# A change to a kernel

A Trainium2 kernel in raw Bass. Each change is traced through the code before it is run; then its result is given, and at the end why.

## The inputs

From the reference program:

~~~python
D_MODEL = 1024
BATCH = 1
SEQ = 512
DEPTH = 2
HEAD_DIM = 64
ROPE_DIMS = HEAD_DIM // 4
ROPE_THETA = 500000.0
Q_BLOCK = 128
CONV_W = 3
CONV_WIDTH = 512
DIFF_HEADS = 4
DIFF_V_DIM = 2 * HEAD_DIM
NSA_HEADS = 8
NSA_GROUPS = 2
NSA_HPG = NSA_HEADS // NSA_GROUPS
CMP_BLOCK = 32
CMP_STRIDE = 16
SEL_BLOCK = 64
SEL_TOPK = 16
N_LOCAL_SEL = 2
WINDOW = 512
PHI_HIDDEN = 128
BRANCH_WIDTH = 512
N_BRANCHES = 3
D_FF = 2816
ALPHA = (2 * DEPTH) ** 0.25
BETA = (8 * DEPTH) ** -0.25
LN_EPS = 1e-5
NEG = -1e30
BIG = 1e30
COL_SIZES = (CONV_WIDTH, CONV_WIDTH, CONV_WIDTH,
             DIFF_HEADS * 2 * HEAD_DIM, DIFF_HEADS * 2 * HEAD_DIM, DIFF_HEADS * DIFF_V_DIM,
             NSA_HEADS * HEAD_DIM, 6 * NSA_GROUPS * HEAD_DIM, N_BRANCHES * NSA_HEADS,
             N_BRANCHES * D_MODEL)
D_IN = sum(COL_SIZES)
SPLIT_POINTS = tuple(int(c) for c in np.cumsum(COL_SIZES)[:-1])
N_MIXERS = 2
N_A_LAYERS = (DEPTH + 1) // 2
N_B_LAYERS = DEPTH // 2
RMS_EPS = 1e-6
def setup_inputs(seed=0):
    out = dict(first_inputs(seed))
    for name, value in second_inputs(seed + 1).items():
        if name != "x":
            out[name + "_2"] = value
    return out
def setup_inputs(seed=0):
    import zlib
    import numpy as np
    out = dict(_drawn_inputs(seed))
    spreads = {}
    factors = {'diff_lambda': 2.957,
     'diff_subln': 6.569,
     'ffn_conv_b': 3.234,
     'a_gate_b_2': 8.0,
     'b_w1_2': 8.0,
     'b_w2_2': 8.0,
     'b_a0_2': 3.055,
     'b_a1_2': 3.023,
     'b_a2_2': 3.154,
     'b_gn_b_2': 8.0,
     'nsa_cmp_pos': 4.416,
     'a_conv_b_2': 3.256,
     'a_b_out_2': 3.48}
    for name, (base, spread) in spreads.items():
        noise = np.random.default_rng([zlib.crc32(name.encode()), seed]).standard_normal(out[name].shape)
        drawn = base * np.exp(spread * noise) if base else spread * noise
        out[name] = __import__('jax').numpy.asarray(drawn.astype(out[name].dtype))
    for name, factor in factors.items():
        out[name] = (out[name] * factor).astype(out[name].dtype)
    return out
~~~

## The kernel

This version passes the check below. Parts that the changes do not touch are left out, as marked.

~~~python
import concourse.bass as bass
from concourse import mybir
from concourse.alu_op_type import AluOpType as ALU
from contextlib import ExitStack
import math
import numpy as np
F32 = mybir.dt.float32
F32R = mybir.dt.float32r
ACT = mybir.ActivationFunctionType
AXX = mybir.AxisListType.X
P = 128
S = 512
D = 1024
KT = D // P
ST = S // P
DEPTH = 2
# ... lines 17 to 22 left out
NCMP = (S - CMP_BLOCK) // CMP_STRIDE + 1
# ... lines 24 to 29 left out
RING = 4
# ... lines 31 to 41 left out
CPL = B_DOWN + C_DOWN
# ... lines 43 to 60 left out
for _name, _n in (("ident", P), ("lane", P), ("maskneg", P), ("mean", P), ("cmask", ST * NCMP),
                  ("cvalid", ST * NCMP), ("cos", S), ("sin", S), ("eps", 1)):
# ... lines 63 to 73 left out
RC = S // P
QU = 4
CH = 64
NC = S // CH
# ... lines 78 to 80 left out
C_LRU_IN, C_LRU_GATE, C_LRU_OUT = 16, 4, 8
C_RKV, C_LORA, C_RWO = 24, 4, 8
C_MQ, C_MK, C_MV, C_MO = 8, 8, 8, 8
HALF = F2T // 2
C_HUP, C_HDN = HALF, 2 * KT
B_MV1 = C_MV // 2 + C_MQ
B_MO = C_MV + C_MQ
B_MFF = B_MO + C_MO
C_TAIL = B_MFF + 2 * (C_HUP + C_HDN)
B_LRU = DEPTH * CPL
B_K0 = B_LRU + C_LRU_IN + C_LRU_GATE
B_LRU_OUT = B_K0 + C_MK
B_TAIL0 = B_LRU_OUT + C_LRU_OUT
B_K1 = B_TAIL0 + C_TAIL
B_RWKV = B_K1 + C_MK
B_LORA = B_RWKV + RING
B_V = B_RWKV + KT + C_LORA
B_R = B_V + KT
# ... lines 99 to 112 stand in the diff
for _name, _n in (("ln", 2 * 6 * KT), ("mem_norm", KT), ("conv_w", 4 * KT), ("conv_b", KT), ("b_in", 2 * KT),
                  ("gate_b", 2 * KT), ("lam", KT), ("b_out", KT), ("mu", 6 * KT), ("w0", KT), ("a0", KT), ("k_k", KT),
                  ("k_a", KT), ("r_k", KT), ("gn_g", KT), ("gn_b", KT), ("rms_eps", 1), ("gn_eps", 1)):
# ... lines 116 to 120 left out
for _name, _n in (("mask1", 2 * CH), ("mask2", 2 * CH), ("upper", SUB), ("lower", SUB), ("reset", S), ("ones", P), ("sel", NHR + 30)):
# ... lines 122 to 152 left out
def build(nc, a, out, stop=None):
    ctx = ExitStack()
    with ctx:
# ... lines 156 to 159 left out
        ps = ctx.enter_context(nc.psum_tensor("ps", [P, 8, 512], F32))
# ... lines 161 to 166 left out
        sb("arena", [P, ARENA, S])
        def over(name, first, n, dt=F32):
            return nc.alloc_sbuf_tensor_at(name, [P, n, S], dt, offset=arena_base + first * S * 4)[:]
        ring, RL = both("ring", [P, RING, CHUNK])
        RHF, RH = both("rounded", [P, RING, CHUNK])
        X, XL = over("X", 0, KT), over("X_lo", 0, KT, F32R)
        AH = over("source_hi", 8, KT, F32R)
        XH, XHF = AH, AH.bitcast(F32)
# ... lines 175 to 182 left out
        def tiles(*parts):
# ... lines 184 to 188 left out
        YH = tiles(over("Y_hi_a", 28, 4, F32R), over("Y_hi", 16, 8, F32R))
        YLs = tiles(over("Y_lo_a", 44, 4, F32R), over("Y_lo_b", 24, 4, F32R), over("Y_lo_c", 36, 4, F32R))
        RS = sb("RS", [P, S])
        G0 = tiles(over("G0_a", 68, 5), over("G0_b", 53, 3))
        GATES = G0 + tiles(over("G1_a", 64, 4), over("G1_b", 32, 4), over("G2_a", 48, 4), over("G2_b", 40, 2), over("G2_c", 52, 1)) + [RS[:]]
        M, ML = G0, tiles(over("M_lo_a", 68, 5, F32R), over("M_lo_b", 53, 3, F32R))
        MR = tiles(over("M_hi", 56, KT, F32R))
# ... lines 196 to 199 left out
        N, NL = over("N", 56, KT), over("N_lo", 56, KT, F32R)
# ... lines 201 to 230 left out
        used = sem("used")
        x_in = [sem(f"x_in{h}") for h in range(4)]
# ... lines 233 to 280 left out
        MIXED = sb("MIXED", [P, KT, S])
# ... lines 282 to 293 left out
        VSGF = VSG[:].rearrange("p t n -> p (t n)")
        CSF = CS[:].rearrange("p t h n -> p (t h n)")
        cos0 = CCOL["cos"][0]
# ... lines 297 to 302 stand in the diff
        TURNING = [t.rearrange("p n s -> p (n s)").rearrange("p (l i c x) -> p l i c x", l=2, i=2, c=NC)
                   for t in (Y[:, 0:KT, :], Z[:, 8:16, :], Z[:, 16:24, :], YL[:, 0:KT, :])]
        def by_pair(t, swapped):
# ... lines 306 to 319 left out
        DIAG = [t.rearrange("p (e n t) -> p e n t", e=2, n=KT)[:, e]
                for t in (VSGF[:, 0:S], VSGF[:, S:2 * S], LEF[:, 0:S], LEF[:, S:2 * S]) for e in range(2)]
# ... lines 322 to 371 left out
        OUT_AT = {i: at for at, i in enumerate((2, 4, 6, 8, 10, 12))}
        FACTOR_AT = {i: at for at, i in enumerate((2, 4, 6, 7, 8, 10, 12))}
        IN_AT = {i: at for at, i in enumerate((0, 3, 5, 9, 11))}
        TOKENS = [slice(h * S // 2, h * S // 2 + S // 2) for h in range(2)]
# ... lines 376 to 386 left out
        lru_in = sem("lru_in")
# ... lines 388 to 397 left out
        src_hi, src_lo = sem("src_hi"), sem("src_lo")
# ... lines 399 to 401 left out
        mix = sem("mix")
# ... lines 403 to 411 left out
            "kp",
            "y", "yc", "center", "sq", "var", "root", "yn", "yt", "out", "hi", "s")}
# ... lines 414 to 419 stand in the diff
            for j in range(RING):
                sp.dma_start(ring[:, j, :], a["weights"][j]).then_inc(landed[j], 16)
                if j == 0:
                    for h in range(KT // 2):
                        two = slice(2 * h, 2 * h + 2)
                        sp.dma_start(X[:, two, :], a["x"][:, two, :]).then_inc(x_in[h], 16)
            sp.dma_start(CST[:], a["cst"]).then_inc(cst_in, 16)
            sp.dma_start(PAR2[:], a["par2"]).then_inc(par2_in, 16)
            def quads(first, end):
                with sp.Fori(first, end) as q:
                    for j in range(RING):
                        sp.wait_ge(used, q * RING + (j + 1 - RING))
                        sp.dma_start(ring[:, j, :], a["weights"][bass.ds(q * RING + j, 1)]
                                     .rearrange("a p c -> (a p) c")).then_inc(landed[j], 16)
            quads(1, B_RWO // RING)
            sp.wait_ge(rw["diag"], 2 * NC * 16)
            sp.wait_ge(rw["back"], 32)
            for c in range(NC):
# ... lines 438 to 443 stand in the diff
                for part in range(4):
                    cols = slice(part * D // 4, part * D // 4 + D // 4)
                    if j or part:
                        sp.wait_ge(rw["back"], 32 + (3 * j + part) * 16)
                    done = landed[j] if part == 3 else rw["back"]
                    sp.dma_start(ring[:, j, cols], a["weights"][B_RWO + j][:, cols]).then_inc(done, 16)
            quads(B_RWO // RING + 1, N_CHUNKS // RING)
            for h in range(2):
                for i, n in enumerate((0, 4)):
                    sp.wait_ge(xr2, 6 * KT + 2 * h + i + 1)
                    sp.dma_start(out[:, n:n + 2, TOKENS[h]], X[:, n:n + 2, TOKENS[h]]).then_inc(out_done, 16)
            sp.wait_ge(out_done, 2 * KT // 2 * 16)
        @block.tensor
        def _(pe):
            mm = nc.tensor.matmul
            def arrived(quad, j):
                pe.wait_ge(landed[j], quad * 16 + 16)
# ... lines 461 to 464 left out
            def warm(bank, n, t=CST):
                for _ in range(n):
                    mm(ps[:, bank, :], cst("mean"), t[:, 0:S], start=True, stop=True)
            def tile(t, k):
                return t[k] if isinstance(t, list) else t[:, k, :]
            def w(j, k):
                return ring[:, j, k * P:k * P + P]
# ... lines 472 to 480 left out
            def high_first(split, bank, hi, lo, rounded, at, ready, base, step=1, banks_free=None, lanes=RING - 1, lag=1):
# ... lines 482 to 501 left out
                for j in range(lanes, RING):
                    if banks_free is not None:
                        pe.wait_ge(banks_free[0], banks_free[1] + (j + 1))
                    product(split + j, j, bank + j, hi, lo)
            def first_quad(split, bank, hi, lo, ready, base, step=1, banks_free=None, lanes=RING - 1, before=None, skewed=False, late=None):
# ... lines 507 to 531 left out
                for j in range(lanes, RING):
                    if banks_free is not None:
                        pe.wait_ge(banks_free[0], banks_free[1] + (j + 1))
                    product(split + j, j, bank + j, hi, lo)
            def product(split, j, bank, hi, lo, between={}):
                for k in range(KT):
                    weights_at(split, j, k)
                    if k in between:
                        between[k]()
                    ins = three(ps[:, bank, :], wh(j, k), wl(j, k), tile(hi, k), tile(lo, k), k == 0, k == KT - 1)
                ins.then_inc(used, 1)
            def tokens(split, j, part, n, bank=0):
                pe.wait_ge(w_lo, split + 1)
                for t in range(ST):
                    for e in range(2):
                        k, c = 2 * part + e, slice(t * P, t * P + P)
                        ins = three(ps[:, bank + t, 0:n], XH[:, k, c], XL[:, k, c], RH[:, j, e * 512:e * 512 + n],
                                    RL[:, j, e * 512:e * 512 + n], k == 0, k == KT - 1)
                ins.then_inc(used, 1)
            def shift(l, i):
                pe.wait_ge((x1pre, x2pre)[i], l * RING + RING + 1)
                mm(ps[:, 4, :], cst("mean"), X[:, 0, :], start=True, stop=True).then_inc(ln["sums"], 1)
# ... lines 554 to 573 left out
            def sums_of(l, i, n):
                at, last = l * 2 + i, n == KT - 1
                pe.wait_ge(ln["xc"], at * KT + n + 1)
                ins = by_block(7, X[:, n, :], False, last)
# ... lines 578 to 642 left out
            for l in range(DEPTH):
# ... lines 644 to 649 left out
                rounded, at = (src_hi, 0) if l == 0 else (ln["hi"], KT)
                high_first(W0, 0, XH, XL, rounded, at, x_ready, l * 16, 2, (zc, l * C_Z), 1 if l == 0 else RING - 1)
                with pe.Fori(1, Z_DQ // RING) as i:
                    for j in range(RING):
                        pe.wait_ge(zc, l * C_Z + i * RING + (j + 1))
                        product(W0 + i * RING + j, j, j, XH, XL)
# ... lines 656 to 771 left out
                for i in range(2):
                    if i == 1:
                        shift(l, 1)
                    for n in range(4):
# ... lines 776 to 780 left out
                        for c in range(3):
                            f = 3 * n + c
                            pe.wait_ge(up_h, l * FT + min(8 * c + 8, FT) + 2)
                            pe.wait_ge(w_lo, W0 + (i * 12 + n_split(B_DOWN) + f + 1))
# ... lines 785 to 865 left out
            def tail(l):
# ... lines 867 to 870 left out
                def values(c):
                    half, j = c // RING, c % RING
                    pe.wait_ge(w_lo, n_split(B + c + half * C_MQ) + 1)
# ... lines 874 to 886 left out
                pe.wait_ge(scaled, 4 + C_LRU_IN + l * KT + KT)
# ... lines 888 to 921 left out
                for c in range(KT):
                    h = c // MT
                    if c >= 4:
                        pe.wait_ge(src_lo, SRC[f"o{l}"] + c - 3)
# ... lines 926 to 933 left out
                for h in range(2):
                    U = B + B_MFF + h * (C_HUP + C_HDN)
                    gemm(U, C_HUP, AH, NL, mup_r, l * F2T + h * HALF, SRC[f"up{l}"] if h == 0 else None, 4, 5 + 6 * l if h == 0 else None, lag=2)
                    def down(i, n):
                        pe.wait_ge(t_ready, i * 4 + (l * 32 + 16 + h * KT + n + 1))
                        for c in range(2):
                            j = (2 * n + c) % RING
                            pe.wait_ge(mup, l * F2T + h * HALF + 8 * c + 8)
                            pe.wait_ge(w_lo, i * 8 + (n_split(U + C_HUP) + 2 * n + c + 1))
# ... lines 943 to 957 left out
                for t in range(2):
                    for c in range(2):
                        j = 2 + c
                        pe.wait_ge(w_lo, n_split(U + C_HUP) + 14 + c + 1)
# ... lines 962 to 972 left out
            gemm(B_LRU, C_LRU_IN, AH, NL, scaled, 0, SRC["lru_in"], 0, 0, third=mem_squares)
            for c in range(C_LRU_GATE):
                half = c // 2
                pe.wait_ge(lru_dve, LRU_CONV + 4 * half + 4)
                arrived((B_LRU + C_LRU_IN + c) // RING, c)
                if c == 0:
                    pe.wait_ge(rms_std, 2)
                if c == 1:
                    pe.wait_ge(scaled, 4 + C_LRU_IN)
# ... lines 982 to 994 left out
            gemm(B_LRU_OUT, C_LRU_OUT, AH, ZL2[:, 16:24, :], t_ready, 0, SRC["lru_out"], skewed=True)
# ... lines 996 to 1011 left out
            def key_tile(n, first=0, end=KT):
                c = key_chunk(n)
                if first == 0:
                    arrived(c // RING, c % RING)
# ... lines 1016 to 1032 left out
            def key_step(k, n):
                pe.wait_ge(mix, k + 1)
                if k == 0:
                    pe.wait_ge(rkv, n + 1)
                    arrived(B_RWKV // RING, n)
# ... lines 1038 to 1053 left out
            arrived(QL, 0)
            for k in range(KT):
                pe.wait_ge(mix, 2 * KT + k + 1)
# ... lines 1057 to 1060 left out
            arrived(QL, 1)
            for k in range(KT):
                pe.wait_ge(mix, 3 * KT + k + 1)
# ... lines 1064 to 1078 left out
            def value_tile(n, first=0, end=KT):
                c = B_V + n
                if first == 0:
                    pe.wait_ge(rkv, 4 + KT if 1 <= n < RING else KT + n + 1)
                    arrived(c // RING, c % RING)
# ... lines 1084 to 1089 left out
            arrived(QL, 2)
# ... lines 1091 to 1102 left out
            pe.wait_ge(mix, 5 * KT)
# ... lines 1104 to 1147 left out
            value_tile(5, 0, 4)
            diagonal_grams(7)
# ... lines 1150 to 1156 stand in the diff
                    pe.wait_ge(rw["bv"], n - 1)
                mm(ps[:, 4 + n % 2, :], cst2("ones"), TMP[n % 2], start=True, stop=True).then_inc(rw["bonus"], 1)
            for n in range(KT):
                c = B_R + n
                if n < RING:
# ... lines 1162 to 1171 stand in the diff
                c, L = u // 2, u % 2
                return LANES[L], QU * L, slice(c * CH, c * CH + CH), c
# ... lines 1174 to 1310 left out
            gemm(B_RWO, C_RWO, AH, OUT_LOW, t_ready, 32, SRC["rwo"], before=(QU, last_turned), skewed=True,
# ... lines 1312 to 1315 left out
        def _(act):
            av = nc.scalar.activation
            def round_chunk(quad, j):
                act.wait_ge(landed[j], quad * 16 + 16)
                av(RH[:, j, FRONT], ring[:, j, FRONT], ACT.Copy).then_inc(w_hi_half, 1)
                av(RH[:, j, BACK], ring[:, j, BACK], ACT.Copy).then_inc(w_hi, 1)
            def ahead(quad, j, end=None):
                if end is None or quad * RING + j + 3 < end:
                    round_chunk(quad + (j + 3) // RING, (j + 3) % RING)
            def last_slot(quad):
                round_chunk(quad, RING - 1)
            def unit_slot(j):
                act.wait_ge(rw["back"], 32 + (3 * j + 3) * 16)
                round_chunk(B_RWO // RING, j)
            def round_run(quad, before):
                act.wait_ge(used, before)
                for j in range(RING - 1):
                    round_chunk(quad, j)
            def squared(l, i, n):
# ... lines 1335 to 1340 left out
                av(SQ[n % 2], X[:, n, :], ACT.Square).then_inc(ln["act"], 1)
            def layer_norm(l, i, bias, following):
# ... lines 1343 to 1349 left out
                if at == 2 * DEPTH - 1:
                    act.wait_ge(par2_in, 16)
                    for n in range(KT):
                        act.wait_ge(s["y"], at * KT + n + 1)
                        av(X[:, n, :], X[:, n, :], ACT.Identity, bias=par(bias, n, 1)).then_inc(xr2, 1)
                        if n >= 1:
                            av(SQX[:, n - 1, :], X[:, n - 1, :], ACT.Square).then_inc(rms_sq, 1)
                        act.wait_ge(xr2, n + 1)
                        av(AH[:, n, :], X[:, n, :], ACT.Copy, scale=par2("ln", n, 1)).then_inc(src_hi, 1)
                    av(SQX[:, KT - 1, :], X[:, KT - 1, :], ACT.Square).then_inc(rms_sq, 1)
                else:
                    for n in range(KT):
                        act.wait_ge(s["y"], at * KT + n + 1)
                        av(XH[:, n, :], X[:, n, :], ACT.Identity, bias=par(bias, n, 1)).then_inc(s["hi"], 1)
# ... lines 1364 to 1371 left out
            for j in range(RING - 1):
                round_chunk(0, j)
                if j == 0:
                    for n in range(KT):
                        if n % 2 == 0:
                            act.wait_ge(x_in[n // 2], 16)
                        av(XH[:, n, :], X[:, n, :], ACT.Copy).then_inc(src_hi, 1)
# ... lines 1379 to 1562 left out
            def split_in(residual, gain, first=0, end=KT + 1, slot_at=None):
                for n in range(first, end):
                    if slot_at is not None and n == slot_at[1]:
                        last_slot(slot_at[0])
                    if n < KT:
                        act.wait_ge(xr2, residual * KT + n + 1)
                        av(AH[:, n, :], X[:, n, :], ACT.Copy, scale=gain[:, n:n + 1]).then_inc(src_hi, 1)
                    if n >= 1:
                        av(SQX[:, n - 1, :], X[:, n - 1, :], ACT.Square).then_inc(rms_sq, 1)
# ... lines 1572 to 1577 left out
            def out_tiles(first, i, gain, bank=0, bias=None):
                for n in range(KT):
# ... lines 1580 to 1583 left out
                    if bias is None:
                        squared(i, n, o)
                        av(N[:, n, :], o, ACT.Copy, scale=gain[:, n:n + 1]).then_inc(t_ready, 1)
                    else:
                        squared(i, n, o, bias=par2(bias, n, 1))
                        av(N[:, n, :], o, ACT.Identity, scale=gain[:, n:n + 1], bias=GB[:, n:n + 1]).then_inc(t_ready, 1)
# ... lines 1590 to 1593 left out
            def copies(first, tiles, dst, at, done, func=ACT.Copy, cols=S, bias=None, bank=0, split=True, end=None):
# ... lines 1595 to 1601 left out
                with act.Fori(0, tiles // RING - (end is not None)) as i:
                    quad(i)
                if end is not None:
                    quad(tiles // RING - 1)
            def rounded(hi, src, ready, base):
                for n in range(KT):
                    act.wait_ge(ready, base + n + 1)
                    av(hi[:, n, :], src[:, n, :], ACT.Copy).then_inc(src_hi, 1)
            def tail(l):
# ... lines 1611 to 1661 left out
                for c in range(KT):
                    act.wait_ge(m_o, l * KT + c + 1)
                    av(AH[:, c, :], ps[:, c % 4, :], ACT.Copy).then_inc(src_hi, 1)
# ... lines 1665 to 1667 left out
                for h in range(2):
                    U = B + B_MFF + h * (C_HUP + C_HDN)
                    def up_squares(i, *tiles):
                        for j in tiles:
# ... lines 1672 to 1690 left out
                    for c in range(C_HDN - (2 if l == 1 and h == 1 else 0)):
                        act.wait_ge(used, U + C_HUP + c + 1)
                        ahead((U + C_HUP + c) // RING, c % RING, B + C_TAIL)
                        if c % 2:
# ... lines 1695 to 1697 left out
                            else:
# ... lines 1699 to 1701 left out
                                squared(6 + 6 * l, n, N[:, n, :])
                                av(N[:, n, :], N[:, n, :], ACT.Copy, scale=gain(l, 5)[:, n:n + 1])
# ... lines 1704 to 1708 left out
                for t in range(2):
                    act.wait_ge(t_ready, 4 + 32 + 24 + KT - 1 + t + 1)
                    av(SQ2[(KT - 1) % 2][:, TOKENS[t]], N[:, KT - 1, TOKENS[t]], ACT.Square).then_inc(rms_sq, 1)
                    av(N[:, KT - 1, TOKENS[t]], N[:, KT - 1, TOKENS[t]], ACT.Copy, scale=gain(l, 5)[:, KT - 1:KT])
# ... lines 1713 to 1715 left out
                for t in range(2):
                    for i, n in enumerate((6, 2)):
                        act.wait_ge(in_add, len(IN_AT) + 2 * t + i + 1)
                        act.dma_start(out[:, n:n + 2, TOKENS[t]], X[:, n:n + 2, TOKENS[t]]).then_inc(out_done, 16)
            act.dma_start(MN, a["mem"]).then_inc(mem_in, 16)
            def lru_tiles(*tiles):
                for n in tiles:
                    act.wait_ge(scaled, 4 + n + 1)
                    av(Z[:, n, :], Z[:, n, :], ACT.Gelu_apprx_tanh if n < KT else ACT.Identity, bias=par2("b_in", n, 1)).then_inc(lru_in, 1)
            for c in range(C_LRU_IN):
                if c == RING + 1:
                    root(0, 7)
                act.wait_ge(used, B_LRU + c + 1)
                if c:
                    ahead((B_LRU + c) // RING, c % RING, B_LRU + C_LRU_IN)
# ... lines 1731 to 1752 left out
            def lru_gates(c):
                act.wait_ge(used, B_LRU + C_LRU_IN + c + 1)
# ... lines 1755 to 1758 left out
            def lru_out_high(*tiles):
                for n in tiles:
                    act.wait_ge(lru_dve, KT + 8 * (n // 4) + 4 + n % 4 + 1)
                    av(AH[:, n, :], Z[:, 16 + n, :], ACT.Copy).then_inc(src_hi, 1)
            LRU_OUT_QUAD = B_LRU_OUT // RING
            for half in range(2):
                tiles = range(4 * half, 4 * half + 4)
# ... lines 1766 to 1768 left out
                for n in tiles:
# ... lines 1770 to 1773 left out
                for n in tiles:
                    av(N[:, n, :], Y[:, n, :], ACT.Exp, scale=LRU[:, 1, n:n + 1]).then_inc(lru_ea, 1)
# ... lines 1776 to 1778 left out
                for n in tiles:
                    act.wait_ge(lru_dve, KT + 8 * half + n % 4 + 1)
                    av(Z[:, 8 + n, :], Z[:, 8 + n, :], ACT.Sqrt).then_inc(lru_m, 1)
            round_chunk(LRU_OUT_QUAD, 0)
            lru_out_high(4, 5)
            round_chunk(LRU_OUT_QUAD, 1)
            lru_out_high(6, 7)
            round_chunk(LRU_OUT_QUAD, 2)
            last_slot(LRU_OUT_QUAD)
            out_tiles(B_LRU_OUT, 2, gain(0, 1), bias="b_out")
            tail(0)
            act.dma_start(CST2[:, 0:NCST2], a["cst2"]).then_inc(cst2_in, 16)
            for n in range(KT):
                act.wait_ge(xr2, 3 * KT + n + 1)
                av(SQX[:, n, :], X[:, n, :], ACT.Square).then_inc(rms_sq, 1)
# ... lines 1794 to 1799 stand in the diff
                av(KH[n], by_chunk(o), ACT.Copy)
                av(AR[:, 1, n, :], o, ACT.Copy, scale=par2("k_k", n, 1))
                if n == 0:
                    act.wait_ge(keys_moved, 16)
                if n == RING:
                    act.wait_ge(kk["sum"], 1)
                av(KSQ[:, n % RING, :], o, ACT.Square, scale=par2("k_k", n, 1)).then_inc(rkv, 1)
            for n in range(RING):
                key_copied(n)
# ... lines 1809 to 1816 left out
            for n in range(KT):
# ... lines 1818 to 1820 left out
                    act.wait_ge(rw["lora_a"], n + 1)
                else:
                    act.wait_ge(used, B_LORA + 3)
# ... lines 1824 to 1831 stand in the diff
            def exps(n):
                act.wait_ge(cum, n + 1)
                av(MID[:, 0, n, :], MID[:, 0, n, :], ACT.Exp, scale=K0)
# ... lines 1835 to 1880 left out
            diagonal(5)
            diagonal(6)
            values(4)
# ... lines 1884 to 1891 stand in the diff
                              SOLVE[:, i].rearrange("p s t -> p (s t)")).then_inc(rw["back"], 16)
            def diagonals():
                act.wait_ge(rw["back"], 16)
                for c in range(NC):
                    for h in range(2):
                        act.dma_start(DIAG[c][h * HD:h * HD + HD, 0:QU, :],
                                      D2[0, c // 2, :, h, c % 2 * CH:c % 2 * CH + CH].rearrange("n p t -> p n t")).then_inc(rw["diag"], 16)
            def bias(n):
# ... lines 1900 to 1907 stand in the diff
            def unit(u):
                c, L = u // 2, u % 2
# ... lines 1910 to 1944 left out
            def output_high(u):
# ... lines 1946 to 1950 left out
                else:
                    ins.then_inc(src_hi, QU)
# ... lines 1953 to 1985 left out
            out_tiles(B_RWO, 8, gain(1, 1))
            tail(1)
        @block.vector
        def _(dve):
            v = nc.vector
            tt, ts, stt = v.tensor_tensor, v.tensor_scalar, v.scalar_tensor_tensor
            def remainder(lo, whole, hi, done, each=1):
                tt(lo, whole, hi, ALU.subtract).then_inc(done, each)
# ... lines 1994 to 1996 left out
            def layer_norm(l, i, gain, bias, done, each):
                s, at = ln, l * 2 + i
                def less(*tiles):
                    for n in tiles:
                        tt(X[:, n, :], X[:, n, :], ps[:, 4, :], ALU.subtract)
                def low(n):
                    if at == 2 * DEPTH - 1:
                        dve.wait_ge(src_hi, HI0 + SRC["lru_in"] + n + 1)
                        stt(NL[:, n, :], X[:, n, :], par2("ln", n, 1), XHF[:, n, :], ALU.mult, ALU.subtract).then_inc(src_lo, 1)
                    else:
                        dve.wait_ge(s["hi"], at * KT + n + 1)
                        stt(XL[:, n, :], X[:, n, :], par(bias, n, 1), XHF[:, n, :], ALU.add, ALU.subtract).then_inc(done, each)
# ... lines 2009 to 2020 left out
                for t in range(KT + 2):
# ... lines 2022 to 2024 left out
                    if t < KT:
                        stt(X[:, t, :], X[:, t, :], par(gain, t, 1), ps[:, 6, :], ALU.mult, ALU.mult).then_inc(s["y"], 1)
                    if t + 2 < KT:
                        less(t + 2)
            def whole_residual(l, i, ready, each, done):
                s, at = ln, l * 2 + i
                xl = XL.bitcast(F32)
                sum_x, sum_q, SHIFT = [ps[:, b, :] for b in (5, 6, 7)]
                for n in range(RING):
                    product = ps[:, n, :]
                    dve.wait_ge(used, ready + each * (n + 1))
                    stt(product, xl[:, n, :], ALPHA, product, ALU.mult, ALU.add)
                    dve.drain()
                    stt(X[:, n, :], XHF[:, n, :], ALPHA, product, ALU.mult, ALU.add).then_inc(done, 1)
# ... lines 2039 to 2041 left out
                for n in range(RING):
                    tt(X[:, n, :], X[:, n, :], SHIFT, ALU.subtract).then_inc(s["xc"], 1)
# ... lines 2044 to 2046 left out
                def shifted_low(n):
                    stt(X[:, n, :], xl[:, n, :], ALPHA, SHIFT, ALU.mult, ALU.subtract)
                dve.drain()
                tt(sum_x, X[:, 0, :], X[:, 1, :], ALU.add)
# ... lines 2051 to 2053 left out
                for n in (2, 3):
                    dve.drain()
                    tt(sum_x, sum_x, X[:, n, :], ALU.add)
                    squares(n)
                for n in range(RING, KT):
                    product, high = ps[:, n - RING, :], XHF[:, n, :]
                    last = n == KT - 1
                    if last:
                        dve.drain()
                        stt(X[:, n, :], high, ALPHA, X[:, n, :], ALU.mult, ALU.add)
                    dve.wait_ge(used, ready + each * (n + 1))
                    if not last:
                        stt(product, high, ALPHA, product, ALU.mult, ALU.add)
                    dve.drain()
                    tt(X[:, n, :], X[:, n, :], product, ALU.add).then_inc(s["xc"], 1)
                    if n < KT - 2:
                        dve.drain()
                        ins = tt(RS[:] if n == KT - 3 else sum_x, sum_x, X[:, n, :], ALU.add)
# ... lines 2072 to 2118 left out
            for n in range(KT):
                dve.wait_ge(src_hi, n + 1)
# ... lines 2121 to 2320 left out
            def low_of(gain, base):
                def part(n):
                    dve.wait_ge(src_hi, HI0 + base + n + 1)
                    stt(NL[:, n, :], X[:, n, :], gain[:, n:n + 1], XHF[:, n, :], ALU.mult, ALU.subtract).then_inc(src_lo, 1)
# ... lines 2325 to 2350 left out
            def residual(i, lo=None):
# ... lines 2352 to 2357 left out
                for t in range(KT + 1):
# ... lines 2359 to 2363 left out
                    if t < KT:
                        dve.drain()
                        tt(X[:, t, :], X[:, t, :], scaled_n, ALU.add).then_inc(xr2, 1)
# ... lines 2367 to 2373 left out
            def end_residual(h, between=None):
# ... lines 2375 to 2382 left out
                scaled_to(N[:, 6:8, t], 6).then_inc(out_add, 1)
                scaled_to(END_SCRATCH[0], 0)
                scaled_to(N[:, 2:4, t], 2).then_inc(out_add, 1)
# ... lines 2386 to 2399 left out
            def remainders(lo, whole, base, first=0, end=KT):
                for n in range(first, end):
                    dve.wait_ge(src_hi, HI0 + base + n + 1)
                    remainder(lo[:, n, :], whole[:, n, :], XHF[:, n, :], src_lo)
            def gain(l, i):
                return par2("ln", (l * 6 + i) * KT, KT)
            def tail(l):
                B = B_TAIL0 if l == 0 else B_TAIL1
                residual(2 + 6 * l, low_of(gain(l, 2), SRC[f"q{l}"]))
# ... lines 2409 to 2428 left out
                for c in range(KT):
                    dve.wait_ge(src_hi, HI0 + SRC[f"o{l}"] + c + 1)
                    remainder(YL[:, c, :], ps[:, c % 4, :], XHF[:, c, :], src_lo)
                squares(4 + 6 * l)
                residual_ahead(4 + 6 * l, low_of(gain(l, 4), SRC[f"up{l}"]))
                last = n_split(B + B_MFF) + RING - 1
# ... lines 2435 to 2439 left out
                for h in range(2):
                    U = B + B_MFF + h * (C_HUP + C_HDN)
                    def up(i, bank):
                        for j in range(RING):
# ... lines 2444 to 2447 left out
                            remainder(HL[:, t, :], HW[:, t, :], HRF[:, t, :], mup)
# ... lines 2449 to 2454 left out
                for n in range(KT if l == 0 else KT - 1):
                    dve.wait_ge(used, B + C_TAIL - C_HDN + 2 * n + 2)
                    tt(N[:, n, :], PART[:, n, :], ps[:, n % 4, :], ALU.add).then_inc(t_ready, 1)
                    if n >= 2:
                        add_square(6 + 6 * l, n - 1)
                if l == 0:
                    residual(6)
                    return
                add_square(12, KT - 2)
                def last_sum(h):
                    dve.wait_ge(used, N_CHUNKS - 2 + h + 1)
                    tt(N[:, KT - 1, TOKENS[h]], PART[:, KT - 1, TOKENS[h]], ps[:, END_BANK[h], TOKENS[h]], ALU.add).then_inc(t_ready, 1)
# ... lines 2467 to 2474 left out
            def lru_scaled(*tiles):
                for n in tiles:
                    dve.wait_ge(used, B_LRU + n + 1)
                    tt(Z[:, n, :], ps[:, n if n < KT else n % RING, :], RS[:], ALU.mult).then_inc(scaled, 1)
            def mem_low(l):
                dve.wait_ge(mem_hi, KT + l + 1)
                remainder(MNL, MN, MNHF, mem_lo)
# ... lines 2482 to 2521 left out
            for n0 in (0, 4):
                dve.wait_ge(lru_in, KT + n0 + 4)
                for n in range(n0, n0 + 4):
                    ts(Z[:, 16 + n, :], Z[:, 8 + n, :], par2("conv_w", 3 * KT + n, 1), par2("conv_b", n, 1), ALU.mult, ALU.add)
                for k in (2, 1, 0):
# ... lines 2527 to 2529 left out
                    for n in range(n0, n0 + 4):
                        y = Z[:, 16 + n, 3 - k:S]
                        ins = stt(y, Z[:, 8 + n, 0:S - 3 + k], par2("conv_w", k * KT + n, 1), y, ALU.mult, ALU.add)
# ... lines 2533 to 2537 left out
            def lru_low(n0):
                remainders(ZL2[:, 16:24, :], Z[:, 16:24, :], SRC["lru_out"], n0, n0 + 2)
            for half in range(2):
                tiles = range(4 * half, 4 * half + 4)
                for n in tiles:
# ... lines 2543 to 2546 left out
                for n in tiles:
                    dve.wait_ge(lru_ea, 12 * half + 4 + 2 * (n % 4) + 1)
                    stt(Z[:, 8 + n, :], N[:, n, :], 1.0, Z[:, 8 + n, :], ALU.add, ALU.mult).then_inc(lru_dve, 1)
# ... lines 2550 to 2574 left out
            def mixed(dst, mu, n):
                stt(dst[:, n, :], Y[:, n, :], par2("mu", mu * KT + n, 1), N[:, n, :], ALU.mult, ALU.add).then_inc(mix, 1)
# ... lines 2577 to 2584 left out
            for n0 in range(0, KT, 2):
                for n in (n0, n0 + 1):
                    stt(N[:, n, :], X[:, n, :], gain(1, 0)[:, n:n + 1], RS[:], ALU.mult, ALU.mult)
                dve.drain()
                for n in (n0, n0 + 1):
                    tt(Y[:, n, 1:S], N[:, n, 0:S - 1], N[:, n, 1:S], ALU.subtract)
                    ts(Y[:, n, 0:1], N[:, n, 0:1], -1.0, None, ALU.mult)
# ... lines 2592 to 2601 left out
            for n in range(KT):
                mixed(MIX_R, 0, n)
            dve.wait_ge(cst2_in, 16)
            def decay(n):
# ... lines 2606 to 2610 left out
                v.tensor_copy(MID[:, 0:2, n, :], t4[:, :, CH // 2 - 1].unsqueeze(1).to_broadcast([P, 2, NC]))
                tt(MID[:, 2, n, :], t4[:, :, CH - 1], t4[:, :, CH // 2 - 1], ALU.subtract)
                tt(T[:, n, :].rearrange("p (c t) -> p c t", c=NC), t4, t4[:, :, CH // 2 - 1:CH // 2].to_broadcast([P, NC, CH]),
# ... lines 2614 to 2619 stand in the diff
            v.reciprocal(ROWS, ROWS).then_inc(kk["root"], 1)
            for n in range(KT):
                k, a, b = KH[n], AR[:, 1, n, :], BH[n]
# ... lines 2623 to 2635 left out
            def r_hat(n):
                dve.wait_ge(used, B_R + n + 1)
                tt(AR[:, 0, n, :], ps[:, (B_R + n) % 4, :], T[:, n, :], ALU.mult).then_inc(rw["r"], 1)
# ... lines 2639 to 2714 left out
            def output_low(u):
# ... lines 2716 to 2718 left out
                else:
                    dve.wait_ge(src_hi, HI0 + SRC["rwo"] + n0 + QU)
                ins = tt(out_of(3, u % 2, c), out_of(0, u % 2, c), four_heads(XHF[:, n0:n0 + QU, t]), ALU.subtract)
                if c == NC - 1:
                    ins.then_inc(src_lo, QU)
# ... lines 2724 to 2738 left out
            for u in range(RU):
# ... lines 2740 to 2760 left out
                if U_WO < u < U_WO + RING:
                    j = u - U_WO - 1
                    dve.wait_ge(w_hi, n_split(B_RWO) + j + 1)
# ... lines 2764 to 2767 left out
            variance(RU - 1)
            normed(RU - 1)
# ... lines 2770 to 2775 stand in the diff
        def _(pool):
            def remainder(split, j):
                pool.wait_ge(w_hi_half, split + 1)
                nc.gpsimd.tensor_tensor(RL[:, j, FRONT], ring[:, j, FRONT], RH[:, j, FRONT].bitcast(F32), ALU.subtract).then_inc(w_lo_half, 1)
                pool.wait_ge(w_hi, split + 1)
                nc.gpsimd.tensor_tensor(RL[:, j, BACK], ring[:, j, BACK], RH[:, j, BACK].bitcast(F32), ALU.subtract).then_inc(w_lo, 1)
            def remainders(split, quads):
                with pool.Fori(0, quads) as i:
                    for j in range(RING):
                        remainder(split + i * RING + j, j)
            for l in range(DEPTH):
                W0 = l * SPL
                if l == 0:
                    remainder(0, 0)
                    pool.wait_ge(w_lo, RING - 1)
                    remainder(RING - 1, RING - 1)
# ... lines 2792 to 2794 left out
                remainder(W0 + n_split(B_DV0), B_DV0 % RING)
                for c in range(B_DV, B_MERGE):
                    remainder(W0 + n_split(c), c % RING)
                remainders(W0 + n_split(B_MERGE), (CPL - B_MERGE) // RING)
            def but_last_slot(first, end, quad):
                remainders(n_split(first), (quad - first) // RING)
                for j in range(RING - 1):
                    remainder(n_split(quad) + j, j)
                pool.wait_ge(w_lo, n_split(quad) + RING)
                remainders(n_split(quad) + RING, (end - quad) // RING - 1)
            first, n = SPLIT_RUNS[0]
            remainders(n_split(first), n // RING)
            first, n = SPLIT_RUNS[1]
            but_last_slot(first, first + n, B_TAIL0 + B_MFF)
            for n in range(KT):
# ... lines 2810 to 2815 stand in the diff
            for u in range(RU):
                B, c, n0 = LANES[u % 2], u // 2, QU * (u % 2)
# ... lines 2818 to 2832 left out
                    pool.wait_ge(rw["ut"], u - 1)
                for b in range(P // SUB):
                    rows, at = slice(b * SUB, b * SUB + SUB), b % 2 * SUB
# ... lines 2836 to 2842 stand in the diff
                for i, n in enumerate((6, 2)):
                    pool.wait_ge(out_add, OUT_AT[12] * (KT - 2) + KT - 2 + 2 * h + i + 1)
                    x = X[:, n:n + 2, TOKENS[h]]
                    nc.gpsimd.tensor_tensor(x, x, N[:, n:n + 2, TOKENS[h]], ALU.add).then_inc(in_add, 1)
# ... lines 2847 to 2904 left out
        first, second = rows(kv[:, D:])
# ... lines 2906 to 2928 left out
def second_constants():
# ... lines 2930 to 2933 left out
    part = {
        "mask1": np.concatenate([r % CH <= t, np.ones((P, CH))], axis=1), "mask2": np.concatenate([r % CH <= t, r % CH < t], axis=1),
        "upper": r % SUB < b, "lower": r % SUB >= b, "reset": np.tile((np.arange(S) % CH != 0)[None], (P, 1)),
# ... lines 2937 to 2940 left out
def constants():
    f = np.float32
    pos = np.arange(S, dtype=f)
    inv = (np.float32(500000.0) ** (-np.arange(0, 16, 2, dtype=f) / f(16))).astype(f)
    ang = (pos[:, None] * inv[None, :]).astype(f)
    cos, sin = np.ones((P, S), f), np.zeros((P, S), f)
# ... lines 2947 to 2951 left out
    t = np.arange(S).reshape(ST, P).T[:, :, None]
# ... lines 2953 to 2960 left out
def kernel(**inputs):
# ... lines 2962 to 2965 left out
    arrays = {
        "x": i["x"][0].T.reshape(KT, P, S).transpose(1, 0, 2),
# ... lines 2968 to 2973 left out
    aps = {k: nc.dram_tensor(f"in_{k}", v.shape, F32, kind="ExternalInput").ap() for k, v in arrays.items()}
    out = nc.dram_tensor("out_x", (P, KT, S), F32, kind="ExternalOutput").ap()
    build(nc, aps, out)
    r = run_bass_kernel_spmd(nc, [{f"in_{k}": v for k, v in arrays.items()}], core_ids=[0])
    return np.ascontiguousarray(r.results[0]["out_x"].transpose(1, 0, 2).reshape(D, S).T)[None]
~~~

## The check

Each version is built for the chip and then run in the instruction-level simulator with its race detector on. The run must end, and the outputs must be finite and agree with the reference within bounds. A version can fail by a data race, a semaphore race, a deadlock, NaN or inf, wrong values, a read of memory that it has not written, or a refusal by the build. The simulator fills memory that was never written with NaN and refuses most reads of bytes that still belong to an earlier tile.

## Change 1, to the kernel above

~~~diff
--- before.py
+++ after.py
@@ -99,14 +99,14 @@
 B_RWO = B_R + KT
 B_TAIL1 = B_RWO + C_RWO
 N_CHUNKS = B_TAIL1 + C_TAIL
-SPLIT_RUNS = ((B_LRU, C_LRU_IN), (B_LRU_OUT, C_LRU_OUT + C_TAIL), (B_RWO, C_RWO + C_TAIL))
+SPLIT_RUNS = ((B_LRU, C_LRU_IN), (B_LRU_OUT, C_LRU_OUT + C_TAIL), (B_R, KT), (B_RWO, C_RWO + C_TAIL))
 SPL = CPL - C_PHI
 def n_split(c):
     if c < CPL:
         return c if c <= B_PHI else c - C_PHI
     return DEPTH * SPL + sum(min(max(c - b, 0), n) for b, n in SPLIT_RUNS)
 HI0 = KT
-SRC = {n: KT * i for i, n in enumerate(("lru_in", "lru_out", "q0", "o0", "up0", "rwo", "q1", "o1", "up1"))}
+SRC = {n: KT * i for i, n in enumerate(("lru_in", "lru_out", "q0", "o0", "up0", "rec", "rwo", "q1", "o1", "up1"))}
 NHR = D // HD
 P2COL = {}
 _at = 0
@@ -297,6 +297,7 @@
         MIX_K, MIX_W, MIX_A = SPARE, MIXED, T
         MIX_G, MIX_V, MIX_R = Z[:, 16:24, :], MIXED, N
         BONUS = MIXED
+        REC_HI, REC_LO = XL, NL
         KSQ, GROWTH = Z[:, 24:28, :], Z[:, 26:28, :]
         TW, TA_, TG = Y[0:HD, 8, :], Y[HD:P, 8, :], Y[:, 10, :]
         AR = over("AR", 8, 2 * KT).rearrange("p (a n) s -> p a n s", a=2)
@@ -414,6 +415,8 @@
         D1 = nc.dram_tensor("diag_in", (2, RC, 2, QU // 2, 2, P, SUB), F32).ap()
         D2 = nc.dram_tensor("diag_out", (2, RC, KT // 2, 2, P, SUB), F32).ap()
         D3 = nc.dram_tensor("mem_keys", (P, KT, S2), F32).ap()
+        D4 = nc.dram_tensor("residual", (P, KT, S), F32).ap()
+        x_saved, x_back = x_in[1], x_in[2]
         block = ctx.enter_context(nc.Block())
         @block.sync
         def _(sp):
@@ -438,6 +441,8 @@
                 for h in range(2):
                     sp.dma_start(DIAG[c][h * HD:h * HD + HD, QU:2 * QU, :],
                                  D2[1, c // 2, :, h, c % 2 * CH:c % 2 * CH + CH].rearrange("n p t -> p n t")).then_inc(rw["diag"], 16)
+            sp.wait_ge(used, B_R + KT)
+            sp.dma_start(X, D4).then_inc(x_back, 16)
             sp.wait_ge(rw["tok"], 6)
             for j in range(RING):
                 sp.wait_ge(used, B_RWO - RING + j + 1)
@@ -1150,7 +1155,8 @@
             value_tile(5, 4)
             value_tile(6)
             value_tile(7)
-            pe.wait_ge(mix, 6 * KT)
+            pe.wait_ge(src_hi, HI0 + SRC["rec"] + KT)
+            pe.wait_ge(src_lo, SRC["rec"] + KT)
             def bonus(n):
                 pe.wait_ge(rw["prod"], n + 1)
                 if n >= 2:
@@ -1162,10 +1168,7 @@
                     pe.wait_ge(rkv, 2 * KT + n + 1)
                 else:
                     pe.wait_ge(rw["r"], n - RING + 1)
-                arrived(c // RING, c % RING)
-                for k in range(KT):
-                    ins = mm(ps[:, c % 4, :], w(c % RING, k), MIX_R[:, k, :], start=(k == 0), stop=(k == KT - 1))
-                ins.then_inc(used, 1)
+                product(n_split(c), c % RING, c % 4, REC_HI, REC_LO)
                 if n >= 2:
                     bonus(n - 2)
             def unit(u):
@@ -1794,6 +1797,8 @@
             root(7, 0, P)
             act.wait_ge(mq, 8)
             act.dma_start(D3, KEYS1).then_inc(keys_moved, 16)
+            act.wait_ge(mix, KT)
+            act.dma_start(D4, X).then_inc(x_saved, 16)
             def key_copied(n):
                 act.wait_ge(used, B_RWKV + n + (C_LORA if n >= RING else 0) + 1)
                 o = ps[:, (0, 1, 2, 3, 0, 3, 1, 2)[n], :]
@@ -1824,8 +1829,17 @@
                 av(VH[n], by_chunk(ps[:, 4 + n % 3, :]), ACT.Sigmoid, bias=par2("a0", n, 1)).then_inc(la, 1)
                 if n == 4:
                     av(G2W, ring[:, 3, :], ACT.Copy).then_inc(rw["g2"], 1)
-            for n in range(RING, KT):
-                key_copied(n)
+            def rec_high(*tiles):
+                for n in tiles:
+                    act.wait_ge(mix, 5 * KT + n + 1)
+                    av(REC_HI[:, n, :], N[:, n, :], ACT.Copy).then_inc(src_hi, 1)
+            act.wait_ge(x_saved, 32)
+            key_copied(4)
+            rec_high(0, 1, 2, 3)
+            key_copied(5)
+            rec_high(4, 5, 6, 7)
+            key_copied(6)
+            key_copied(7)
             act.wait_ge(kk["sum"], 2)
             av(ROWS, ps[:, 7, 0:P], ACT.Sqrt).then_inc(kk["root"], 1)
             av(JUNK[:], par2("rms_eps"), ACT.Exp)
@@ -1884,8 +1898,12 @@
             diagonal(7)
             act.wait_ge(rw["in"], RC * 16)
             solve_in(1)
+            REC_QUAD = B_R // RING
+            round_chunk(REC_QUAD, 0)
             for n in range(5, KT):
                 values(n)
+                round_chunk(REC_QUAD, n - 4)
+            round_chunk(REC_QUAD + 1, 0)
             def solved(i):
                 act.wait_ge(rw["solved"], i + 1)
                 act.dma_start(D2[i].rearrange("c n h (b s) t -> (c n h b) (s t)", b=P // SUB),
@@ -1900,8 +1918,11 @@
                 act.wait_ge(rw["bv"], n + 1)
                 av(BONUS[:, n, :], BONUS[:, n, :], ACT.Identity, bias=par2("gn_b", n, 1)).then_inc(rw["bias"], 1)
             solved(0)
+            round_chunk(REC_QUAD + 1, 1)
             diagonals()
+            round_chunk(REC_QUAD + 1, 2)
             av(JUNK[:], par2("rms_eps"), ACT.Sqrt)
+            round_chunk(REC_QUAD + 1, 3)
             for n in range(4):
                 bias(n)
             solved(1)
@@ -2614,6 +2635,9 @@
                    ALU.subtract).then_inc(cum, 1)
             for n in range(KT):
                 decay(n)
+            for n in range(KT):
+                dve.wait_ge(src_hi, HI0 + SRC["rec"] + n + 1)
+                remainder(REC_LO[:, n, :], N[:, n, :], REC_HI[:, n, :].bitcast(F32), src_lo)
             dve.wait_ge(kk["root"], 1)
             ts(ROWS, ROWS, 1e-12, None, ALU.max)
             dve.drain()
@@ -2770,6 +2794,7 @@
             gated(RU - 1)
             output_low(RU - 1)
             mem_low(1)
+            dve.wait_ge(x_back, 32)
             squares(8)
             tail(1)
         @block.gpsimd
@@ -2810,6 +2835,8 @@
                 pool.wait_ge(rw["ext"], n + 1)
                 d = STAGE[:, n % 2].rearrange("p c h t -> p (c h) t")
                 nc.gpsimd.tensor_tensor(d, d, cst2("upper").unsqueeze(1).to_broadcast([P, 2 * RC, SUB]), ALU.mult).then_inc(rw["cut"], 1)
+            for c in range(B_R, B_R + KT):
+                remainder(n_split(c), c % RING)
             pool.wait_ge(rw["hat"], KT)
             for L in range(2):
                 nc.gpsimd.memset(LANES[L]["sh"], 0.0)
@@ -2836,7 +2863,7 @@
                     ins = nc.gpsimd.tensor_copy(B["xt"][rows, :, at:at + SUB], B["xd"][rows])
                 ins.then_inc(rw["xtd"], 1)
                 pool.wait_ge(rw["xtd"], u + 1)
-            first, n = SPLIT_RUNS[2]
+            first, n = SPLIT_RUNS[3]
             remainder(n_split(first) + RING - 1, RING - 1)
             but_last_slot(first + RING, first + n, B_TAIL1 + B_MFF)
             for h in range(2):
~~~

### Trace

1. The hunks, in order.
- `SPLIT_RUNS` gains `(B_R, KT)`, so split numbers from `B_RWO` on rise by 8. `SRC` gains `"rec"` = 40, and `rwo`, `q1`, `o1`, `up1` rise by 8.
- `REC_HI, REC_LO = XL, NL`: float32r views of the bytes of `X` (arena tiles 0-7) and `N` (tiles 56-63).
- New DRAM tensor `D4`; `x_saved`, `x_back` reuse `x_in[1]`, `x_in[2]`.
- SP: waits `used >= B_R + KT`, restores `X` from `D4`, `x_back` += 16.
- PE: the `mix` wait becomes waits on `src_hi`, `src_lo`; the r matmuls become `product(...)` on `REC_HI`, `REC_LO`, banks `c % 4`.
- ACT: waits `mix >= KT`, saves `X` to `D4`; waits `x_saved >= 32`; `rec_high` copies `N` into `REC_HI` between `key_copied` calls; eight `round_chunk` calls for quads `REC_QUAD` and `REC_QUAD + 1`.
- DVE: eight remainders into `REC_LO`; wait `x_back >= 32` before `squares(8)`.
- Pool: eight `remainder` calls for chunks `B_R..B_R+7`; index 2 becomes 3.

2. Reused semaphores. `x_in[1]` and `x_in[2]` each reach 16 at the first load, awaited by `act.wait_ge(x_in[n // 2], 16)`. One more DMA each takes them to 32, so the waits for 32 can only be met by the save and the restore respectively.

3. Counts. `src_hi` stands at `HI0 + 40` = 48 after `up0`; `rec_high` takes it to 49..56, and PE waits for 8 + 40 + 8 = 56. `src_lo` goes 41..48, and PE waits for 48. `n_split(B_R + n)` for n = 0..7 follows the second run directly; ACT rounds eight chunks and Pool makes eight remainders, in chunk order. `SPLIT_RUNS[3]` is the old `[2]`. The numbers agree.

4. Save and restore of `X`. Does the save read a finished `X`? ACT has already passed `act.wait_ge(xr2, 3 * KT + n + 1)` for n = 0..7. Does `rec_high` overwrite `X` too early? The save is closed by `act.wait_ge(x_saved, 32)`. DVE's reads `stt(N[:, n, :], X[:, n, :], ...)` precede `mixed(MIX_R, 0, n)`, which `mix >= 41 + n` covers. The restore waits for `used >= B_R + KT`, raised by the last r product, the last PE reader of `REC_HI`; the Trainium skill, page "TensorE: Matmul & The Clock Gate", states that matmuls complete in program order. DVE's reads of `REC_HI` are behind `src_lo >= 48`, which PE awaited. Later readers sit behind `dve.wait_ge(x_back, 32)`. SP's knowledge of the save runs ACT → `src_hi` → PE → `used`. This part holds.

5. Could `rec_high` close a cycle with DVE? ACT waits on `mix` 41..48, raised before `decay`. DVE waits on `src_hi` 49..56 after `decay`, whose inner waits (lines 2606 to 2610) are left out; the ACT loop ending in the sigmoids lies before `rec_high`. `key_copied(4)` and `key_copied(5)` wait on `used` for key tiles, which PE issues before its new waits. PE's `kk["sum"]` lines are not printed. No cycle shows. The in-place `remainder` reads and writes the same bytes of `N` element for element, after the copy it awaits.

6. The rounding buffer `RH`/`RL`. `round_chunk` waits only on `landed[j]`. SP reloads slot j after `used >= q * RING + j + 1 - RING`, so the previous chunk's matmuls are finished. `RL` aliases the ring (`both("ring", ...)`), and Pool's remainder rewrites the slot in place after `w_hi_half` and `w_hi`. If `RH` held other data in the RWKV phase, the rounds would clobber it; `G2W`, `STAGE`, `SOLVE` and `LANES` are defined in left-out lines, so that is not decided here.

7. Positions, with chunk numbers relative to `B_V`. `B_RWKV + KT + C_LORA` = `B_V`, `B_R` = `B_V + 8`, `B_RWO` = `B_V + 16`. `round_chunk(REC_QUAD, j)` needs chunk `B_R + j` landed, which needs `used >= B_V + 4 + j + 1`, that is value tile 4 + j.
- j = 0: value tile 4; ACT has already run `values(4)`.
- j = 1, 2, 3: after `values(5)`, `values(6)`, `values(7)`; the matching value tiles are done.
- `round_chunk(REC_QUAD + 1, 0)` needs chunk `B_R + 4`, which needs `used >= B_R + 1`: the first r product.

8. What does the first r product need? `rkv >= 2 * KT + 1` = 17, the same threshold as before, `src_hi`, `src_lo`, and `weights_at(split, 0, k)`, which is left out; the remainder slot it reads is written only by Pool's new `remainder`. `value_tile` waits on `rkv` values 9 and up, and `key_copied` supplies 1..8. Which later ACT lines raise `rkv` is in left-out text; `values(n)` is the only printed candidate, and eight calls give 9..16.
A wait for 17..20 must be met in the passing code, so another left-out source adds at least four, and those come before the r products. All `values` calls precede the new round, so those increments are issued by then if they come from that region.

9. Pool's order. The remainders follow the `rw["ext"]` loop, n = 0..7, fed by `diagonal(7)` and earlier, all ahead of the first new round on ACT. Remainder 0 needs round 0, which comes after `act.wait_ge(rw["in"], RC * 16)` and `solve_in(1)`; these depend on `rw["cut"]`, which Pool raises before the remainders. Remainders 4..7 need rounds 4..7; Pool then waits on `rw["hat"]`. Does anything before round 7 on ACT need Pool's later work? `solved(0)` waits on `rw["solved"] >= 1` and `diagonals()` waits on `rw["back"] >= 16`, its own DMA. The raiser of `rw["solved"]` is not printed.

10. PE's loop against ACT. Product n = 0..3 needs rounds 0..3. n = 2 is followed by `bonus(0)`, waiting on `rw["prod"]` from DVE. Round 4 needs product 0 only; rounds 5, 6, 7 need products 1, 2, 3. Product 3 comes after `bonus(0)`. Products 4..7 wait on `rw["r"]` 1..4 from `r_hat`, and on rounds 4..7. Round 5 sits behind `solved(0)`. A cycle forms if DVE places `r_hat(5)` or later, or anything behind product 5, ahead of the solve that raises `rw["solved"]` to 1. DVE's lines 2639 to 2714 are left out; the printed lines show no such order.

11. SP. The new wait `used >= B_R + KT` stands after the diagonal DMAs. Chunks `B_R + 4..B_R + 7` were issued by `quads(1, B_RWO // RING)` earlier, so SP holds back nothing the products need. The same threshold, `B_RWO - RING + j + 1` at j = 3, was already awaited a few lines on. Both new DMAs are float32 to float32 without a cast, which suits the SP and ACT queues; all 128 partitions are used.

12. Weighing. Every new access that is printed has its closing line. The riskiest is ACT's write of `REC_HI` over `X` and the DMA back over it: closed by `act.wait_ge(x_saved, 32)`, `sp.wait_ge(used, B_R + KT)` and `dve.wait_ge(x_back, 32)`. The open risks lie in unprinted lines: a cycle through `rw["solved"]` first, then other data aliasing `RH` or tiles 0-7. No fault follows from the printed code, so the forecast is a pass.

Verdict before the run: it passes the check (chance of passing: 62 in 100).

### Result

The version passed the check. It also gave the right result on a Trainium2 chip.

## Why change 1 passed

A near version read memory that it had not written, or went out of bounds:

~~~text
RuntimeError: Attempt to read data for sbuf tensor X_51 (id: 11) accessed memory that's potentially conflicting with
  - X_lo_52 (line 169, 
~~~

From that version to this one:

~~~diff
--- before.py
+++ after.py
@@ -2638,5 +2638,5 @@
             for n in range(KT):
                 dve.wait_ge(src_hi, HI0 + SRC["rec"] + n + 1)
-                remainder(REC_LO[:, n, :], N[:, n, :], X[:, n, :], src_lo)
+                remainder(REC_LO[:, n, :], N[:, n, :], REC_HI[:, n, :].bitcast(F32), src_lo)
             dve.wait_ge(kk["root"], 1)
             ts(ROWS, ROWS, 1e-12, None, ALU.max)
~~~

The change parks the rounded receptance input in the arena bytes of `X`. `REC_HI` is `XL`, and `X, XL = over("X", 0, KT), over("X_lo", 0, KT, F32R)` are two tensors over the same bytes. Once `av(REC_HI[:, n, :], N[:, n, :], ACT.Copy)` has run, those bytes were last written under the name `X_lo`.

The rule comes from the check and the message: the simulator refuses most reads under one tensor's name of bytes that belong to another. The near version subtracted `X[:, n, :]`, and the message names that pair, a read of `X_51` conflicting with `X_lo_52`. This version reads `REC_HI[:, n, :].bitcast(F32)`, a float32 view of the tensor that was written, behind `dve.wait_ge(src_hi, HI0 + SRC["rec"] + n + 1)`.

The passing kernel also writes these bytes as `XL` and later returns them to `X`; in `whole_residual` the low part is read as `xl = XL.bitcast(F32)`, and `X[:, n, :]` is written before it is read. The change keeps that pattern: `sp.dma_start(X, D4)` rewrites all of `X` after `used >= B_R + KT`, and `dve.wait_ge(x_back, 32)` holds the later readers.

Both forms address the same bytes behind the same wait, so the near version would likely compute the same values on a chip; not run.

The trace in hindsight. Step 4 came nearest, by closing the save, the overwrite and the restore of `X`. No step asked under which name DVE reads the high part, the line the near version broke. Step 7 calls chunk `B_V + 4 + j` "value tile 4 + j"; that is right, since `value_tile` sets `c = B_V + n`. Step 8 is false where it says that `key_copied` supplies `rkv` 1..8: `key_step` waits on `rkv >= n + 1` before the matmuls of key tile n, and `key_copied(n)` waits on `used` for those matmuls, so the first counts come from an earlier, left-out source. Its "eight calls give 9..16" and its extra source for 17..20 rest on that wrong base and on left-out lines; step 6's alias of `RL` rests on the unprinted `both`; steps 5, 9 and 10 also leaned on left-out lines. The pass settles, for these runs, the cycle through `rw["solved"]` and other data in `RH` or tiles 0-7.

To carry over. When a change writes a buffer through a second tensor laid over the same arena bytes, check that each read uses the name of the last write (a `bitcast` of that tensor), and that the old name is rewritten and awaited before it is read again.
